# A change to a kernel

A Trainium2 kernel in raw Bass. Each change is traced through the code before it is run; then its result is given, and at the end why.

## The inputs

From the reference program:

~~~python
D_MODEL = 2048
BATCH = 1
SEQ = 256
DEPTH = 1
DEC_BATCH = 8
DEC_SEQ = 16
PAST_LEN = 128
CHUNK = 64
HEAD_DIM = 128
A_HEADS = 8
A_LEFT_CHUNKS = 8
A_WINDOW = A_LEFT_CHUNKS * CHUNK
REL_CLIP = 128
B_HEADS = 8
FOX_QBLOCK = 128
A_WIDTH = A_HEADS * HEAD_DIM
B_WIDTH = B_HEADS * HEAD_DIM
PEER_HEADS = 8
PEER_NKEYS = 128
PEER_EXPERTS = PEER_NKEYS * PEER_NKEYS
PEER_TOPK = 16
PEER_QDIM = 256
PEER_HALF = PEER_QDIM // 2
PEER_TOK_BLOCK = 64
FORGET_BIAS_INIT = 3.0
EPS = 1e-6
IN_SPLITS = (A_WIDTH, A_WIDTH, A_WIDTH, B_WIDTH, B_WIDTH, B_WIDTH, B_HEADS, D_MODEL, D_MODEL)
IN_WIDTH = sum(IN_SPLITS)
ATT_SCALE = HEAD_DIM ** -0.5
kernel_name = "hybrid_stream_chunkband_fox_peer_step"
_drawn_inputs = setup_inputs
def setup_inputs(seed: int = 0) -> dict:
    key = jax.random.key(seed)
    ks = jax.random.split(key, 24)
    nrm = lambda k, shape, scale: jax.random.normal(k, shape, jnp.float32) * scale
    la = min(A_WINDOW, PAST_LEN)
    return {
        "x_prompt": nrm(ks[0], (BATCH, SEQ, D_MODEL), 1.0),
        "x_sample": nrm(ks[1], (DEC_BATCH, DEC_SEQ, D_MODEL), 1.0),
        "cache_a_k": nrm(ks[2], (DEPTH, DEC_BATCH, la, A_HEADS, HEAD_DIM), 1.0),
        "cache_a_v": nrm(ks[3], (DEPTH, DEC_BATCH, la, A_HEADS, HEAD_DIM), 1.0),
        "cache_b_k": nrm(ks[4], (DEPTH, DEC_BATCH, PAST_LEN, B_HEADS, HEAD_DIM), 1.0),
        "cache_b_v": nrm(ks[5], (DEPTH, DEC_BATCH, PAST_LEN, B_HEADS, HEAD_DIM), 1.0),
        "cache_b_lf": jax.nn.log_sigmoid(FORGET_BIAS_INIT + nrm(ks[6], (DEPTH, DEC_BATCH, PAST_LEN, B_HEADS), 1.0)),
        "ln1": 1.0 + nrm(ks[7], (DEPTH, D_MODEL), 0.02),
        "w_in": nrm(ks[8], (DEPTH, D_MODEL, IN_WIDTH), D_MODEL ** -0.5),
        "b_f": FORGET_BIAS_INIT + nrm(ks[9], (DEPTH, B_HEADS), 0.5),
        "qn_a": 1.0 + nrm(ks[10], (DEPTH, HEAD_DIM), 0.02),
        "kn_a": 1.0 + nrm(ks[11], (DEPTH, HEAD_DIM), 0.02),
        "qn_b": 1.0 + nrm(ks[12], (DEPTH, HEAD_DIM), 0.02),
        "kn_b": 1.0 + nrm(ks[13], (DEPTH, HEAD_DIM), 0.02),
        "rel_bias": nrm(ks[14], (DEPTH, A_HEADS, 2 * REL_CLIP + 1), 0.1),
        "w_br_a": nrm(ks[15], (DEPTH, A_WIDTH, D_MODEL), A_WIDTH ** -0.5),
        "w_br_b": nrm(ks[16], (DEPTH, B_WIDTH, D_MODEL), B_WIDTH ** -0.5),
        "w_out": nrm(ks[17], (DEPTH, D_MODEL, D_MODEL), D_MODEL ** -0.5),
        "ln2": 1.0 + nrm(ks[18], (DEPTH, D_MODEL), 0.02),
        "w_pq": nrm(ks[19], (DEPTH, D_MODEL, PEER_HEADS * PEER_QDIM), D_MODEL ** -0.5),
        "sub_keys": nrm(ks[20], (DEPTH, 2, PEER_NKEYS, PEER_HALF), PEER_HALF ** -0.5),
        "peer_u": nrm(ks[21], (DEPTH, PEER_EXPERTS, D_MODEL), D_MODEL ** -0.5),
        "peer_v": nrm(ks[22], (DEPTH, PEER_EXPERTS, D_MODEL), PEER_HEADS ** -0.5),
    }
def setup_inputs(seed=0):
    import zlib
    import numpy as np
    out = dict(_drawn_inputs(seed))
    spreads = {}
    factors = {'ln1': 2.809, 'qn_a': 6.964, 'qn_b': 5.464, 'kn_b': 2.753, 'rel_bias': 3.186, 'ln2': 4.038}
    for name, (base, spread) in spreads.items():
        noise = np.random.default_rng([zlib.crc32(name.encode()), seed]).standard_normal(out[name].shape)
        drawn = base * np.exp(spread * noise) if base else spread * noise
        out[name] = __import__('jax').numpy.asarray(drawn.astype(out[name].dtype))
    for name, factor in factors.items():
        out[name] = (out[name] * factor).astype(out[name].dtype)
    return out
~~~

## The kernel

This version passes the check below. Parts that the changes do not touch are left out, as marked.

~~~python
from contextlib import ExitStack
import concourse.bass as bass
from concourse import mybir
F32 = mybir.dt.float32
U32 = mybir.dt.uint32
U8 = mybir.dt.uint8
ALU = mybir.AluOpType
ACT = mybir.ActivationFunctionType
AX = mybir.AxisListType.X
P = 128
D = 2048
KT = D // P
TT = 3
T = TT * P
CW = 512
HC = CW // P
NCH = D // CW
# ... lines 18 to 23 left out
SQ = P // STREAMS
CHUNK = 64
TOPK = 16
PH = 8
SLOTS = PH * TOPK
TURN = 4
TURNS = SLOTS // TURN
IDX = 4
DC = D // 2
QUAD = 4
QUADS = P // QUAD
UBUF = (8, 6)
STEPS = 9
FEW = TOPK // 2
RANK = 2 * P
# ... lines 39 to 45 stand in the diff
PASS_HALVES = ((1, 1, 2), (4, 1, 2), (4, 1, 2), (4, 1, 2))
OUT_HALVES = (2, 2, 2, 2)
QUERY_HALVES = (2, 2, 0, 0)
HEAD_SLOTS = SLOTS // NCH
CONSTS = 19
EPS = 1e-6
ATT_SCALE = float(P) ** -0.5
MASKED = -1e30
FCOL = 6 * WIDTH
GCOL = FCOL + HEADS
CHUNKS = 6 * GROUPS + 5 * NCH
GATES, OUT, PQ = 6 * GROUPS, 6 * GROUPS + 3 * NCH, 6 * GROUPS + 4 * NCH
class Count:
    def __init__(self, sem, by=1):
        self.sem, self.value, self.by = sem, 0, by
# ... lines 61 to 125 left out
    def after(self, c, s=NP - 1):
# ... lines 127 to 137 left out
class Prompt:
    def __init__(self, sem, urow, vrow, dense, ES):
        self.urow, self.vrow, self.dense = urow, vrow, dense
# ... lines 141 to 149 left out
        self.pair_placed = sem("pair_placed")
        self.act_turned = sem("act_turned")
        self.act_placed = sem("act_placed")
        self.grid_made = sem("grid_made")
        self.apart = sem("apart")
        self.j_hot = sem("j_hot")
        self.i_hot = sem("i_hot")
        self.a_hot = sem("a_hot")
        self.g_done = sem("g_done")
# ... lines 159 to 165 left out
def build(nc, a):
    with ExitStack() as ctx:
        def sb(name, shape, dt=F32):
            return ctx.enter_context(nc.sbuf_tensor(name, shape, dt))
        def sem(name):
            return ctx.enter_context(nc.semaphore(name))
        bigs = sb("bigs", [P, 8 * D])
        bigr = sb("bigr", [P, 9 * D])
        hr = sb("hr", [P, 2 * D])
        yTr = sb("yTr", [P, 2 * D])
        spare = sb("spare", [P, 3 * DC])
        rows = bigs[:, 0:4 * D].rearrange("p (n d) -> p n d", n=4)
        xTs = bigs[:, 4 * D:5 * D].rearrange("p (k n) -> p k n", k=KT)
        yTs = bigs[:, 5 * D:6 * D]
        xn2s = bigs[:, 6 * D:7 * D]
        hs = bigs[:, 7 * D:8 * D]
        wring = bigr[:, 0:4 * D].rearrange("p (a b c) -> p a b c", a=NP, b=KP)
        xTr = bigr[:, 4 * D:6 * D].rearrange("p (k n) -> p k n", k=KT)
        work = bigr[:, 6 * D:9 * D]
        stage = sb("stage", [P, 2, CW])
        normed = sb("normed", [P, 2, CW])
        pwork = sb("pwork", [P, 12 * P])
        fold = sb("fold", [P, 20 * P])
# ... lines 189 to 192 left out
        tri, ntri, stri, triB, ntriB, maskC, maskO = (fold[:, n * P:(n + 1) * P] for n in range(7))
        gains = fold[:, 7 * P:11 * P].rearrange("p (g n) -> p g n", g=4)
        ys = fold[:, 11 * P:13 * P].rearrange("p (w n) -> p w n", w=2)
        clfb = fold[:, 13 * P:17 * P].rearrange("p (j b n) -> p j b n", j=HC, b=STREAMS)
        wf = fold[:, 17 * P:18 * P].rearrange("p (k h) -> p k h", k=KT)
        subT = fold[:, 18 * P:20 * P].rearrange("p (s n) -> p s n", s=2)
# ... lines 199 to 216 left out
        pair = fold[:, 0:4 * P].rearrange("p (t n s) -> p t n s", t=2, n=2)
        pairT = [fold[:, n * P:(n + 2) * P].rearrange("p (n s) -> p n s", n=2) for n in (6, 18)]
        rdots, ractT, gates_r = (fold[:, n * P:(n + 2) * P].rearrange("p (t s) -> p t s", t=2) for n in (8, 12, 14))
        hidx, eidx_r = (fold[:, n * P:(n + 2) * P].bitcast(U32).rearrange("p (t s) -> p t s", t=2) for n in (10, 4))
        iotaP = fold[:, 16 * P:17 * P]
# ... lines 222 to 226 left out
        ps = ctx.enter_context(nc.psum_tensor("ps", [P, 8, CW], F32))
# ... lines 228 to 257 left out
        S = Front(sem, "s", (2,), 0, True)
        R = Front(sem, "r", (0, 1), CHUNKS, False)
        def lay(F, xT, att, y, h, mixed, xn2, prob):
# ... lines 261 to 267 left out
            F.gate = mixed[:, KT * F.tokens:KT * F.tokens + 2 * F.n * CW].rearrange("p (s t c) -> p s t c", s=2, t=F.n)
# ... lines 269 to 273 left out
        lay(S, xTs, hs[:, :], yTs[:, :], hs[:, :].rearrange("p (t d) -> p t d", t=1), work,
            xn2s[:, :].rearrange("p (t d) -> p t d", t=1), pwork)
        lay(R, xTr, hr[:, :], yTr[:, :], hr[:, :].rearrange("p (t d) -> p t d", t=2), work,
            work[:, 0:2 * D].rearrange("p (t d) -> p t d", t=2), pwork)
        ckT = work[:, 0:2 * D].rearrange("p (j b n) -> p j b n", j=HC, b=STREAMS)
        cv = yTr[:, :].rearrange("p (j b n) -> p j b n", j=HC, b=STREAMS)
        biasS = work[:, 2 * D:3 * D].rearrange("p (w h n) -> p w h n", w=2, h=HEADS)
        biasR = work[:, 0:D].rearrange("p (w h n) -> p w h n", w=2, h=HEADS)
        ln2b = spare[:, 0:D]
        S.junk, R.junk = rows[:, 0, :], work[:, 0:D]
        xTs_flat = xTs[:, :, :].rearrange("p k n -> p (k n)")
        xTr_flat = xTr[:, :, :].rearrange("p k n -> p (k n)")
        wflat = wring[:, :, :, :].rearrange("p a b c -> p a (b c)")
        ES = Experts(sem, "s", 2 * SLOTS, TURNS, [rows[:, n, :] for n in (0, 1)],
                     [rows[:, 2, :], rows[:, 3, :], xTs_flat, yTs[:, :]])
# ... lines 289 to 307 stand in the diff
            return k % EACH == DIAG and k < DIAGS * EACH
        dots_order = sorted(range(2 * SLOTS), key=lambda k: k + LATE + 0.5 if diag(k) else k)
        dots_before = {k: at for at, k in enumerate(dots_order)}
        rowT = [wflat[:, n, :].rearrange("p (k n) -> p k n", k=KT) for n in range(2)]
        block = ctx.enter_context(nc.Block())
        @block.sync
        def _(sp):
            def chunk(n, pieces):
                for s, (w, k0, col) in enumerate(pieces):
                    sp.wait_ge(piece_done, NP * n + s + 1)
                    if not isinstance(n, int):
                        sp.sem_inc(sp_turn, 1)
                    src = w[k0 * P:(k0 + KP) * P, bass.ds(col, CW)].rearrange("(k p) c -> p k c", p=P)
                    sp.dma_start(wring[:, s, :, :], src).then_inc(w_loaded[s], 16)
            def full(w, col):
                return [(w, KP * s, col) for s in range(NP)]
            sp.dma_start(ln1s[:, :], a["ln1"]).then_inc(S.xT_loaded, 16)
            sp.dma_start(xTs[:, :, :], a["xTs"].rearrange("p (k n) -> p k n", k=KT)).then_inc(S.xT_loaded, 16)
            for F in (S, R):
                c0 = F.chunk0
                for G in range(2 * GROUPS):
                    br, g = G // GROUPS, G % GROUPS
                    for c in range(3):
                        chunk(c0 + 3 * G + c, full(a["w_in"], (3 * br + c) * WIDTH + g * CW))
                        if F is S and G == 0 and c == 0:
                            sp.dma_start(S.h, a["x"][2 * P:T, :].rearrange("(t p) d -> p t d", p=P)
                                         ).then_inc(S.x_loaded, 16)
                with sp.Fori(0, NCH) as i:
                    n = i * 3 + (c0 + GATES)
                    chunk(n, full(a["w_in"], GCOL + i * CW))
                    chunk(n + 1, full(a["w_in"], GCOL + D + i * CW))
                    chunk(n + 2, [(a["w_br_a"], 0, i * CW), (a["w_br_a"], KP, i * CW),
                                  (a["w_br_b"], 0, i * CW), (a["w_br_b"], KP, i * CW)])
                sp.wait_ge(F.y_copied, 2 * HEADS)
                sp.wait_ge(F.v_stored, 16 * 2 * GROUPS * F.n)
                sp.dma_start(F.h, a["x"][F.tiles[0] * P:(F.tiles[-1] + 1) * P, :].rearrange("(t p) d -> p t d", p=P)
                             ).then_inc(F.x_again, 16)
                with sp.Fori(0, NCH) as i:
                    chunk(i + (c0 + OUT), full(a["w_out"], i * CW))
                with sp.Fori(0, NCH) as i:
                    chunk(i + (c0 + PQ), full(a["w_pq"], i * CW))
            sp.wait_ge(ES.v_free, len(ES.vrow) + SLOTS)
            sp.dma_start(a["y"][2 * P:T, :], hs[:, :]).then_inc(y_stored, 16)
            for i in range(P):
                b = i % VD
                if i == 0:
                    sp.wait_ge(ER.u_free, last_dot(0) + 1)
# ... lines 355 to 361 stand in the diff
            for t in range(2):
                sp.wait_ge(ER.y_summed, 2 * (t + 1))
                sp.wait_ge(ER.v_free, SLOTS * (t + 1))
                sp.dma_start(a["y"][t * P:(t + 1) * P, :], R.h[:, t, :]).then_inc(y_stored, 16)
            sp.wait_ge(y_stored, 16 * TT)
        @block.gpsimd
        def _(pool):
            order = Count(made)
            def link(ins):
                order.inc(ins)
                pool.wait_ge(made, order.value)
            def select(m, keep, base, pattern, rows_by, fill):
                return pool.affine_select(out=m, in_=m, compare_op=keep, fill=fill, base=base, pattern=pattern,
                                          channel_multiplier=rows_by)
# ... lines 376 to 427 left out
            for G in range(2 * GROUPS):
# ... lines 429 to 436 left out
                br, cols = "ab"[G // GROUPS], slice((G % GROUPS) * CW, (G % GROUPS + 1) * CW)
# ... lines 438 to 442 left out
            pool.iota(iotaP, pattern=[[1, P]], base=0, channel_multiplier=0,
                      allow_small_or_imprecise_dtypes=True).then_inc(ER.grid_made, 1)
# ... lines 445 to 450 left out
            def gather(E, table, row, loaded, free, count, col):
                pool.wait_ge(free, count)
                pool.sem_inc(pool_turn, 1)
                pool.indirect_dma_start(row, None, table[:, :], bass.IndirectOffsetOnAxis(ap=col, axis=0)
                                        ).then_inc(loaded, 16)
            def turn(E, tau, at, first=False):
# ... lines 457 to 459 left out
                pool.tensor_copy(idxnow[:, at, :], eidx_s[:, bass.ds(tau * TURN, TURN)]).then_inc(E.idx_now, 1)
                pool.wait_ge(E.idx_now, tau + 1)
                NU, NV = len(E.urow), len(E.vrow)
                for s in range(TURN):
                    gather(E, a["peer_u"], E.urow[s % NU], E.u_loaded[s % NU], E.u_free, tau * TURN + s + 1,
                           idxnow[:, at, s:s + 1])
                    if not first:
                        gather_v(E, tau - 1, (at - 1) % IDX, s)
            def gather_v(E, tau, at, s):
                NV = len(E.vrow)
                gather(E, a["peer_v"], E.vrow[s % NV], E.v_loaded[s % NV], E.v_free, tau * TURN + s + 1,
                       idxnow[:, at, s:s + 1])
# ... lines 472 to 515 left out
        def _(pe):
            mm = pe.matmul
            sk = dict(skip_group_check=True)
            pe.sem_inc(piece_done, NP)
            def part(F, n, s, src, k0, bank, kt=KT):
                pe.wait_ge(w_loaded[s], (n + 1) * 16)
                for k in range(KP):
                    for t in range(F.n):
                        last = mm(ps[:, bank + t, :], src[:, k0 + k, t * P:(t + 1) * P], wring[:, s, k, :],
# ... lines 525 to 529 left out
            def turn_tiles(F, u0, ready, done, read, src):
                for t in range(F.n):
# ... lines 532 to 535 left out
                    for j in range(HC):
                        last = pe.transpose(ps[:, 6 + u % 2, j * P:(j + 1) * P], src(t)[:, j * P:(j + 1) * P],
                                            ident[:, :])
                    last.then_inc(done, 1)
            def group(F, G, fill):
# ... lines 541 to 570 left out
                def scores(j):
# ... lines 572 to 574 left out
                    A = ps[:, 4 + j % 2, :]
                    if F.streams:
                        mm(A[:, 2 * P:3 * P], q_of(j, 0), F.kT[:, j, :], start=True, stop=True, **sk)
                        if br:
                            f = F.lfb[:, 0, j, :]
                            mm(A[:, 2 * P:3 * P], f, ntriB[:, :], start=False, stop=True, **sk)
                            if H == HEADS:
                                mm(A[:, 3 * P:3 * P + HEADS], triB[:, :], lf[:, 2, :], start=False, stop=True, **sk)
                            mm(A[:, 0:2 * P].rearrange("p (m n) -> p m n", m=2),
                               clfb[:, j, :, :].rearrange("p b n -> p (b n)"),
                               stri[:, :].unsqueeze(1).to_broadcast([P, 2, P]), start=False, stop=True, **sk)
                        for g in range(STREAMS // 2):
                            own = slice(2 * SQ * g, 2 * SQ * (g + 1))
                            last = mm(ps[own, 4 + j % 2, 0:2 * P], q_of(j, 0)[:, own],
                                      ckT[:, j, 2 * g:2 * g + 2, :].rearrange("p b n -> p (b n)"),
                                      start=False, stop=True, **sk)
                    else:
                        mm(A[:, 0:P], q_of(j, 0), F.kT[:, j, 0:P], start=True, stop=True, **sk)
                        last = mm(A[:, P:3 * P], q_of(j, 1), F.kT[:, j, :], start=False, stop=True, **sk)
                        f0, f1 = (F.lfb[:, t, j, :] for t in range(2)) if br else (None, None)
                        extra = ((0, f0, ntri), (1, f0, stri), (2, f1, ntri)) if br else ()
                        if H == HEADS:
                            for t in range(2):
                                mm(A[:, 3 * P + t * HEADS:3 * P + (t + 1) * HEADS], tri[:, :], lf[:, t, :],
                                   start=False, stop=True, **sk)
                        for m, left, right in extra:
                            last = mm(A[:, m * P:(m + 1) * P], left[:, :], right[:, :], start=False, stop=True, **sk)
                        if not br:
                            last = mm(A[:, 3 * P:3 * P + 1], ident[:, :], ident[:, 0:1], start=False, stop=True, **sk)
                    last.then_inc(F.s_done, 1)
                def turn_probs(j):
# ... lines 606 to 609 left out
                    for m in range(F.blocks):
                        last = pe.transpose(ps[:, 6, m * P:(m + 1) * P], F.prob[:, j % 2, m * P:(m + 1) * P],
                                            ident[:, :])
                    last.then_inc(F.pt_done, 1)
                def values(j):
# ... lines 615 to 618 left out
                    Y = ps[:, 7, :]
# ... lines 620 to 623 left out
                    if F.streams:
                        pe.wait_ge(cache_loaded[1], 16 * (G + 1))
                        mm(Y[:, 0:P], pt(2), vh(0), start=True, stop=True, **sk)
                        for m in range(2):
                            for g in range(STREAMS // 2):
                                own = slice(2 * SQ * g, 2 * SQ * (g + 1))
                                last = mm(ps[own, 7, 0:P], pt(m)[:, own], cv[:, j, 2 * g + m, :],
                                          start=False, stop=True, **sk)
                    else:
                        mm(Y[:, 0:P], vh(0), pt(0), start=True, stop=True, **sk)
                        mm(Y[:, P:2 * P], vh(0), pt(1), start=False, stop=True, **sk)
                        last = mm(Y[:, P:2 * P], vh(1), pt(2), start=False, stop=True, **sk)
# ... lines 636 to 650 left out
            def turn_y(F, H):
# ... lines 652 to 654 left out
                pe.transpose(ps[:, 3, 0:P], ys[:, H % 2, :], ident[:, :]).then_inc(F.y_turned, 1)
            def forget_gate(F):
                pe.wait_ge(small_loaded, 16 * 8)
                pe.wait_ge(F.biased, HC)
                for t in range(F.n):
                    col = (F.tiles[0] + t) * HEADS
                    for k in range(KT):
                        last = mm(ps[:, 5, col:col + HEADS], F.xT[:, k, t * P:(t + 1) * P], wf[:, k, :],
                                  start=(k == 0), stop=(k == KT - 1))
                last.then_inc(F.f_done, 1)
            def front(F):
# ... lines 666 to 678 left out
                def turn_m(i):
                    for t in range(n):
                        pe.wait_ge(F.mixed, i * n + (t + 1))
                        pe.wait_ge(F.m_placed, i * n + (t + 1))
                        for j in range(HC):
                            last = pe.transpose(ps[:, 6 + t % 2, j * P:(j + 1) * P], stage[:, t, j * P:(j + 1) * P],
# ... lines 685 to 704 left out
                def turn_h(i):
                    for t in range(n):
# ... lines 707 to 710 left out
                        for j in range(HC):
                            last = pe.transpose(ps[:, 6 + u % 2, j * P:(j + 1) * P], stage[:, t, j * P:(j + 1) * P],
# ... lines 713 to 728 left out
                def keys(i):
                    for t in range(n):
# ... lines 731 to 734 left out
                        for j in range(HC):
                            last = mm(ps[:, 4 + u % 2, j * P:(j + 1) * P], F.pqT[:, j, t * P:(t + 1) * P],
                                      subT[:, j % 2, :], start=(j == 0), stop=True, **sk)
                        last.then_inc(F.key_done, 1)
                def turn_pq(i):
                    turn_tiles(F, n * i, F.pq_read, F.pq_turned, F.pq_placed, lambda t: stage[:, t, :])
# ... lines 741 to 754 left out
                keys(NCH - 1)
            def turn_pair(t):
                pe.wait_ge(picked, NCH * (t + 2))
                for n in range(2):
                    last = pe.transpose(ps[:, 6, (2 * t + n) * P:(2 * t + n + 1) * P], pair[:, t, n, :], ident[:, :])
                last.then_inc(ER.pair_turned, 1)
            def turn_acts(t):
                pe.wait_ge(ER.acts_ready, t + 1)
                pe.transpose(ps[:, 7, t * P:(t + 1) * P], gates[t], ident[:, :]).then_inc(ER.act_turned, 1)
            def scatter(t):
                for q in range(QUADS):
                    g = QUADS * t + q
                    b = g % 2
                    pe.wait_ge(ER.i_hot, g + 1)
                    pe.wait_ge(ER.a_hot, g + 1)
# ... lines 770 to 776 stand in the diff
                pe.wait_ge(ER.g_placed, 2 * QUADS)
                for i in range(P):
# ... lines 779 to 786 stand in the diff
                k = m * EACH + DIAG
                pe.wait_ge(ER.u_loaded[ring(k)], landed(k))
                for s in range(NP):
                    if m:
                        pe.wait_ge(ER.rows_placed, NP * (m - 1) + s + 1)
                    for j in range(KP):
                        d = (KP * s + j) * P
                        last = pe.transpose(ps[:, s, j * P:(j + 1) * P], ER.urow[ring(k)][:, d:d + P], ident[:, :])
                    last.then_inc(ER.rows_turned, 1)
                if m >= 2:
                    pe.wait_ge(ER.u_free, dots_before[k - 2 * EACH] + 1)
                for s in range(NP):
                    pe.wait_ge(ER.rows_placed, NP * m + s + 1)
                    for j in range(KP):
                        last = mm(ps[:, 4 + m % 2, 0:P], rowT[m % 2][:, KP * s + j, :], xTr[:, KP * s + j, 0:P],
# ... lines 802 to 811 left out
            dense()
        @block.scalar
        def _(act):
# ... lines 815 to 834 left out
            def log_sigmoid(F):
                z, w = lfw[:, 0, F.own, :], lfw[:, 1, F.own, :]
                act.wait_ge(F.z_ready, 1)
                act.activation(w, z, ACT.Abs).then_inc(F.z_steps, 1)
                act.wait_ge(F.z_steps, 1)
                act.activation(w, w, ACT.Exp, scale=-1.0).then_inc(F.z_steps, 1)
                act.wait_ge(F.z_steps, 2)
                act.activation(w, w, ACT.Ln, bias=1.0).then_inc(F.z_steps, 1)
            def front(F, experts):
                n, t0 = F.n, F.tiles[0]
                def blocks(bank):
                    return ps[:, bank, :].rearrange("p (j n) -> p j n", j=HC)
# ... lines 847 to 851 left out
                def scale(t):
                    return rstd[:, 0, t0 + t:t0 + t + 1]
                def place_y(H):
                    act.wait_ge(F.y_turned, H + 1)
                    act.activation(F.yT[:, H // HEADS, H % HEADS, :], ps[:, 3, 0:P], ACT.Copy).then_inc(F.y_copied, 1)
                for G in range(2 * GROUPS):
                    H0, br, cols = HC * G, "ab"[G // GROUPS], slice((G % GROUPS) * CW, (G % GROUPS + 1) * CW)
                    for c in range(2):
                        act.wait_ge(piece_done, F.after(3 * G + c))
                        for t in range(n):
# ... lines 862 to 864 left out
                            act.activation(stage[:, t, :], ps[:, 2 * c + t, :], ACT.Copy, scale=scale(t)
# ... lines 866 to 878 left out
                    for t in range(n):
                        act.activation(F.v[:, t, :], ps[:, F.v_bank + t, :], ACT.Copy, scale=scale(t)).then_inc(F.proj_read, 1)
# ... lines 881 to 893 left out
                    def exps(j):
                        act.wait_ge(F.max_ready, H0 + j + 1)
                        for w, (m, k) in enumerate(F.segments):
                            x = F.prob[:, j % 2, m * P:(m + k) * P]
                            last = act.activation(x, x, ACT.Exp, bias=nmax[:, j % 2, w:w + 1],
                                                  accum_out=rowsum[:, j % 2, w:w + 1])
                        last.then_inc(F.exp_done, 1)
                    def copy_probs(j):
                        act.wait_ge(F.pt_done, H0 + j + 1)
                        act.activation(F.probT[:, j % 2, :], ps[:, 6, 0:F.blocks * P], ACT.Copy
                                       ).then_inc(F.pt_copied, 1)
                    def copy_y(j):
                        H = H0 + j
                        act.wait_ge(F.y_done, H + 1)
                        if F.streams:
                            if H >= 2:
                                act.wait_ge(F.y_turned, H - 1)
                            act.activation(ys[:, H % 2, :], ps[:, 7, 0:P], ACT.Copy).then_inc(F.y_read, 1)
                        else:
                            act.activation(F.yT[:, H // HEADS, H % HEADS, :], ps[:, 7, 0:F.tokens], ACT.Copy
# ... lines 914 to 936 left out
                for i in range(NCH):
                    for s in range(2):
# ... lines 939 to 941 left out
                        for t in range(n):
                            act.activation(F.gate[:, s, t, :], ps[:, 2 * s + t, :], ACT.Sigmoid, scale=scale(t)
# ... lines 944 to 983 left out
                for i in range(NCH):
                    act.wait_ge(piece_done, F.after(PQ + i))
                    for t in range(n):
# ... lines 987 to 989 left out
                        act.activation(stage[:, t, :], ps[:, 2 * (i % 2) + t, :], ACT.Copy,
                                       scale=rstd[:, 1, t0 + t:t0 + t + 1]).then_inc(F.pq_read, 1)
# ... lines 992 to 1010 left out
            def place_pair(t):
                act.wait_ge(ER.pair_turned, t + 1)
                act.activation(pairT[t], ps[:, 6, 2 * t * P:(2 * t + 2) * P].rearrange("p (n t) -> p n t", n=2),
                               ACT.Copy).then_inc(ER.pair_placed, 1)
            def distances(q):
                b = q % 2
                if q >= 2:
                    act.wait_ge(ER.a_hot, q - 1)
                    act.wait_ge(ER.g_done, q - 1)
                for w, hot in ((1, hot_j), (0, hot_i)):
                    for n in range(QUAD):
                        last = act.activation(hot[:, b, n, :], iotaP, ACT.Abs, scale=-1.0,
                                              bias=pairT[0][:, w, q * QUAD + n:q * QUAD + n + 1])
                last.then_inc(ER.apart, 1)
            def hots(q):
                b = q % 2
                act.wait_ge(ER.apart, q + 1)
                act.activation(hot_j[:, b, :, :], hot_j[:, b, :, :], ACT.Relu, scale=-1.0, bias=1.0
                               ).then_inc(ER.j_hot, 1)
                act.activation(hot_i[:, b, :, :], hot_i[:, b, :, :], ACT.Relu, scale=-1.0, bias=1.0
                               ).then_inc(ER.i_hot, 1)
            def scaled(t, q):
                g = QUADS * t + q
# ... lines 1034 to 1040 stand in the diff
                last.then_inc(ER.a_hot, 1)
            def early_distances(q):
                if q >= 2:
                    act.wait_ge(ER.j_hot, QUADS + q - 1)
                for n in range(QUAD):
                    last = act.activation(hot_i[:, q % 2, n, :], iotaP, ACT.Abs, scale=-1.0,
                                          bias=pairT[1][:, 1, q * QUAD + n:q * QUAD + n + 1])
                last.then_inc(ER.apart, 1)
            def early_hot(q):
# ... lines 1050 to 1055 stand in the diff
                act.wait_ge(ER.act_turned, t + 1)
                act.activation(ractT[:, t, :], ps[:, 7, t * P:(t + 1) * P], ACT.Copy).then_inc(ER.act_placed, 1)
                act.wait_ge(ER.act_placed, t + 1)
# ... lines 1059 to 1065 stand in the diff
                if m >= 2:
                    act.wait_ge(ER.diag_done, m - 1)
                for s in range(NP):
                    act.wait_ge(ER.rows_turned, NP * m + s + 1)
                    act.activation(rowT[m % 2][:, KP * s:KP * (s + 1), :],
                                   ps[:, s, :].rearrange("p (j n) -> p j n", j=KP), ACT.Copy).then_inc(ER.rows_placed, 1)
            act.wait_ge(piece_done, R.after(PQ + NCH - 1))
            for m in range(DIAGS):
                place_rows(m)
            gate_exps(1)
            place_pair(0)
            prompt_gelu(0)
            act.wait_ge(y_stored, 16)
            act.wait_ge(ER.pair_placed, 1)
            act.wait_ge(ER.grid_made, 1)
            distances(0)
            hots(0)
            scaled(0, 0)
            for q in range(QUADS):
                if q + 1 < QUADS:
                    distances(q + 1)
                    hots(q + 1)
                    scaled(0, q + 1)
                place_table(0, q)
            gate_exps(2)
# ... lines 1091 to 1100 stand in the diff
                if q + 1 < QUADS:
                    scaled(1, q + 1)
                place_table(1, q)
        @block.vector
        def _(dve):
            order, roots = Count(dve_order), Count(root_done)
            def step(ins):
                order.inc(ins)
            def settle():
                dve.wait_ge(dve_order, order.value)
            def link(ins):
                step(ins)
                settle()
            def root(dst, src, work_, width):
                link(dve.tensor_scalar(src, src, 1.0 / width, EPS, ALU.mult, ALU.add))
# ... lines 1116 to 1122 left out
            def prepare(F):
# ... lines 1124 to 1135 left out
                root(rstd[:, 0, F.own], ssq[:, 0, F.own], nwork[:, F.own], D)
                dve.sem_inc(F.rstd_ready, 1)
            def forget_gate(F):
                dve.wait_ge(F.f_done, 1)
                for t in F.tiles:
                    dve.scalar_tensor_tensor(lfw[:, 0, t, :], ps[:, 5, t * HEADS:(t + 1) * HEADS],
# ... lines 1142 to 1147 left out
            def front(F, experts, between=None):
                n, t0 = F.n, F.tiles[0]
                for G in range(2 * GROUPS):
                    br, g, H0 = G // GROUPS, G % GROUPS, HC * G
                    for c in range(2):
                        for t in range(n):
# ... lines 1154 to 1161 left out
                            link(dve.tensor_tensor(normed[:, t, :], stage[:, t, :], stage[:, t, :], ALU.mult))
# ... lines 1163 to 1165 left out
                        for t in range(n):
                            for j in range(HC):
                                blk = slice(j * P, (j + 1) * P)
                                last = dve.scalar_tensor_tensor(normed[:, t, blk], stage[:, t, blk],
# ... lines 1170 to 1172 left out
                        if c and br:
                            dve.wait_ge(F.lf_ready, 1)
                            for j in range(HC):
                                h = HC * g + j
                                for t in range(n):
                                    last = dve.tensor_copy(F.lfb[:, t, j, :],
                                                           lf[:, t0 + t, h:h + 1].to_broadcast([P, P]))
                                if F.streams:
                                    last = dve.tensor_copy(clfb[:, j, :, :],
                                                           clf[:, h, :].unsqueeze(2).to_broadcast([P, STREAMS, SQ]))
# ... lines 1183 to 1186 left out
                    def bias(j):
# ... lines 1188 to 1191 left out
                        A, X = ps[:, 4 + j % 2, :], F.prob[:, j % 2, :]
# ... lines 1193 to 1196 left out
                        if H == HEADS and F.streams:
                            link(dve.tensor_copy(crow[:, 0:HEADS], A[:, 3 * P:3 * P + HEADS]))
                            link(dve.tensor_tensor(two(crow[:, HEADS:]), crow[:, 0:HEADS].unsqueeze(1).to_broadcast([P, 2, HEADS]),
                                                   other[:, :].unsqueeze(2).to_broadcast([P, 2, HEADS]), ALU.add))
# ... lines 1201 to 1212 left out
                        elif F.streams:
                            step(dve.tensor_tensor(two(X[:, 0:2 * P]), two(A[:, 0:2 * P]),
                                                   two(crow[:, HEADS:])[:, :, h:h + 1].to_broadcast([P, 2, P]), ALU.add))
# ... lines 1216 to 1239 left out
                    bias(0)
                    bias(1)
# ... lines 1242 to 1244 left out
                    bias(2)
                    norm(2)
                    experts(HALVES[G][3])
                    bias(3)
# ... lines 1249 to 1252 left out
                for i in range(NCH):
                    experts(PASS_HALVES[i][0])
                    for s in range(2):
                        dve.wait_ge(piece_done, i * (3 * NP) + F.after(GATES + 2, 2 * s + 1))
                        for t in range(n):
                            dve.tensor_tensor(F.gate[:, s, t, :], ps[:, 2 * s + t, :], F.gate[:, s, t, :], ALU.mult
# ... lines 1259 to 1261 left out
                    for t in range(n):
                        dve.wait_ge(F.prod_ready, i * (2 * n) + 2 * n)
                        dve.wait_ge(F.m_placed, i * n + t + 1)
                        dve.tensor_tensor(stage[:, t, :], F.gate[:, 0, t, :], F.gate[:, 1, t, :], ALU.add
# ... lines 1266 to 1268 left out
                for i in range(NCH):
                    dve.wait_ge(piece_done, F.after(OUT + i))
                    for t in range(n):
                        ht = F.h[:, t, i * CW:(i + 1) * CW]
                        step(dve.tensor_tensor(ht, ps[:, 2 * (i % 2) + t, :], ht, ALU.add))
                    settle()
                    dve.wait_ge(ln2_loaded, 16)
                    for t in range(n):
                        if i:
                            dve.wait_ge(F.n_turned, n * (i - 1) + t + 1)
                        cols = slice(i * CW, (i + 1) * CW)
                        dve.tensor_tensor(stage[:, t, :], F.h[:, t, cols], ln2b[:, cols], ALU.mult).then_inc(F.h_ready, 1)
# ... lines 1281 to 1283 left out
                root(rstd[:, 1, t0:t0 + n], ssq[:, 1, t0:t0 + n], nwork[:, t0:t0 + n], D)
# ... lines 1285 to 1304 left out
            def pick(F, k, scratch, parts):
# ... lines 1306 to 1318 left out
                def sums(i):
                    def run():
                        both = kval[:, per * i:per * (i + 1), :].rearrange("p (h s) k -> p h s k", s=2)
                        step(dve.tensor_tensor(cand[:, :, 0:TOPK], both[:, :, 0, 0:1].to_broadcast([P, ph, TOPK]),
                                               both[:, :, 1, :], ALU.add))
                        step(dve.tensor_tensor(cand[:, :, TOPK:CANDS].rearrange("p h (i j) -> p h i j", j=FEW),
                                               both[:, :, 0, 1:TOPK].unsqueeze(3).to_broadcast([P, ph, TOPK - 1, FEW]),
                                               both[:, :, 1, 0:FEW].unsqueeze(2).to_broadcast([P, ph, TOPK - 1, FEW]),
# ... lines 1327 to 1335 left out
                def places(i):
                    def run():
# ... lines 1338 to 1340 left out
                        if i == parts - 1:
                            link(dve.tensor_copy(bmax[:, :], best[:, :, 0]))
                            dve.tensor_tensor(best, best, bmax[:, :].unsqueeze(2).to_broadcast([P, PH, TOPK]),
# ... lines 1344 to 1348 left out
                        step(dve.tensor_scalar(upper[:, slots], cij[:, 0, slots], float(RANK), float(FEW * RANK), ALU.is_equal,
# ... lines 1350 to 1352 left out
                        step(dve.tensor_tensor(numbered[:, :, 1:], both,
                                               ranks[:, 1:].unsqueeze(1).to_broadcast([P, ph, 2 * TOPK]),
# ... lines 1355 to 1359 left out
                def lookup(i, half):
                    def run():
                        slots = slice(ph * i * TOPK, ph * (i + 1) * TOPK)
                        n, width = ph * TOPK, TOPK + 1 - half
                        apart = room[:, 0:n * width]
                        link(dve.tensor_tensor(apart.rearrange("p (h k i) -> p h k i", h=ph, k=TOPK),
                                               ranked[half].unsqueeze(2).to_broadcast([P, ph, TOPK, width]),
                                               cij[:, half, slots].rearrange("p (h k) -> p h k", h=ph)
                                               .unsqueeze(3).to_broadcast([P, ph, TOPK, width]), ALU.bitwise_xor))
                        found = cijf[:, half, slots] if F.streams else pair[:, t, half, slots]
                        link(dve.tensor_reduce(found, apart.rearrange("p (s i) -> p s i", i=width), AX, ALU.min))
# ... lines 1371 to 1384 left out
                def finish():
# ... lines 1386 to 1388 left out
                    last = dve.tensor_tensor(best, best, bsum[:, :].unsqueeze(2).to_broadcast([P, PH, TOPK]), ALU.mult)
# ... lines 1390 to 1435 left out
            stages = pick(S, 0, work[:, D:D + DC], NCH)
            for i in range(NCH):
                for _ in range(STEPS):
                    stages.pop(0)()
                stream_turns(PICK_HALVES[i])
            stages.pop()()
            dve.sem_inc(ES.v_free, NV - NV // 2)
            stages = pick(R, 1, spare[:, D:D + DC], NCH)
            def pick_steps(count):
                for _ in range(count):
                    stages.pop(0)()
# ... lines 1447 to 1449 left out
            finish_first = stages.pop()
            def diagonal(k):
                m = k // EACH
                dve.wait_ge(ER.diag_done, m + 1)
                dve.scalar_tensor_tensor(stage[:, 0, (m % 2) * P:(m % 2 + 1) * P], ps[:, 4 + m % 2, 0:P],
                                         rstd[:, 1, 0:1], ident[:, :], ALU.mult, ALU.mult,
                                         accum_out=rdots[:, 0, k:k + 1]).then_inc(ER.u_free, 1)
            def dot(k):
                t, s = divmod(k, SLOTS)
                u = ring(k)
                dve.wait_ge(ER.u_loaded[u], landed(k))
                dve.scalar_tensor_tensor(ER.urow[u], ER.urow[u], 1.0, R.xn2[:, t, :], ALU.mult, ALU.mult,
                                         accum_out=rdots[:, t, s:s + 1]).then_inc(ER.u_free, 1)
            def prompt_acts(t):
# ... lines 1464 to 1479 stand in the diff
                h = R.h[:, t, DC:D]
                dve.wait_ge(ER.v_loaded[v], 16 * (k // VBUF + 1))
                if k:
                    dve.wait_ge(ER.v_free, k)
                dve.scalar_tensor_tensor(h, ER.vrow[v], gates[t][:, s:s + 1], h, ALU.mult, ALU.add
                                         ).then_inc(ER.v_free, 1)
            stages += pick(R, 2, spare[:, D:D + DC], NCH)
            for at, k in enumerate(dots_order):
                if diag(k):
                    diagonal(k)
                else:
                    dot(k)
                if k == SLOTS + 1:
# ... lines 1493 to 1513 stand in the diff
            for t in range(2):
                for c in range(2):
                    ht = R.h[:, t, c * CW:(c + 1) * CW]
                    dve.tensor_tensor(ht, ps[:, 2 * t + c, :], ht, ALU.add).then_inc(ER.y_summed, 1)
def kernel(x_prompt, x_sample, cache_a_k, cache_a_v, cache_b_k, cache_b_v, cache_b_lf, ln1, w_in, b_f,
           qn_a, kn_a, qn_b, kn_b, rel_bias, w_br_a, w_br_b, w_out, ln2, w_pq, sub_keys, peer_u, peer_v):
    import numpy as np
    import concourse.bacc as bacc
    from concourse.bass_utils import run_bass_kernel_spmd
    def tidy(z):
        return np.ascontiguousarray(z)
    x = np.concatenate([np.asarray(x_prompt)[0], np.asarray(x_sample).reshape(P, D)], axis=0)
    w_in0 = np.asarray(w_in)[0]
    table = np.asarray(rel_bias)[0]
    q, k = np.arange(P)[:, None], np.arange(P)[None, :]
    def spread(distance):
        return tidy(table[:, np.clip(distance, -P, P) + P].transpose(1, 0, 2).reshape(P, HEADS * P))
# ... lines 1531 to 1555 left out
    outs = {"y": (T, D), "k_a": (T, WIDTH), "v_a": (T, WIDTH), "k_b": (T, WIDTH), "v_b": (T, WIDTH), "lf": (T, HEADS)}
    nc = bacc.Bacc("TRN2", target_bir_lowering=False, num_devices=1)
    arrays, aps = {}, {}
    for name, z in ins.items():
        arrays[f"in_{name}"] = np.ascontiguousarray(z)
        aps[name] = nc.dram_tensor(f"in_{name}", z.shape, F32, kind="ExternalInput").ap()
    for name, shape in outs.items():
        aps[name] = nc.dram_tensor(f"out_{name}", shape, F32, kind="ExternalOutput").ap()
    build(nc, aps)
    r = run_bass_kernel_spmd(nc, [arrays], core_ids=[0]).results[0]
    got = {name: np.asarray(r[f"out_{name}"]) for name in outs}
    S = TT * P - P
# ... lines 1568 to 1572 left out
    return (got["y"][:S].reshape(1, S, D), got["y"][S:].reshape(STREAMS, SQ, D),
# ... lines 1574 to 1576 left out
~~~

## The check

Each version is built for the chip and then run in the instruction-level simulator with its race detector on. The run must end, and the outputs must be finite and agree with the reference within bounds. A version can fail by a data race, a semaphore race, a deadlock, NaN or inf, wrong values, a read of memory that it has not written, or a refusal by the build. The simulator fills memory that was never written with NaN and refuses most reads of bytes that still belong to an earlier tile. The race detector takes semaphore waits and drains, with what follows from them, as order. Queue order serves between TensorE's matmuls and transposes, except in the row-tile case below; on another engine it does not order a compute instruction's write after an earlier compute instruction's read, whatever the distance. It also counts as data races, when nothing orders them, two engines on one PSUM bank and 32-partition quadrant, reads included; two matmuls from different row tiles of one tiling mode into one bank and quadrant; and two Pool instructions in which different Q7 cores both read or both write the same 16 partitions, the cores being counted from each operand's start partition. A wait on an engine's compute instruction covers its earlier compute instructions. Most reads of SBUF or PSUM bytes last written under another tensor's name are refused, padding included.

## Change 1, to the kernel above

~~~diff
--- before.py
+++ after.py
@@ -39,7 +39,7 @@
 CANDS = TOPK + (TOPK - 1) * FEW
 VBUF = 5
 VD = 4
-EARLY = 16
+ROWS = 8
 DIAG, EACH, DIAGS, LATE = 3, 4, 29, 7
 HALVES = ((2, 1, 2, 1, 1), (1, 1, 2, 1, 1), (1, 1, 2, 1, 1), (1, 2, 2, 1, 0))
 PICK_HALVES = (0, 1, 1, 0)
@@ -289,19 +289,27 @@
         ER = Prompt(sem, [spare[:, 0:D], work[:, 2 * D:3 * D]] + ES.urow + ES.vrow + [wflat[:, n, :] for n in range(NP)],
                     [yTr[:, n * DC:(n + 1) * DC] for n in range(4)] + [work[:, 2 * D + DC:3 * D]],
                     [spare[:, n * DC:(n + 1) * DC] for n in range(2)] + [work[:, 2 * D:2 * D + DC], spare[:, 2 * DC:]], ES)
-        table = [bigs[:, :].rearrange("p (i t) -> p i t", t=P), bigr[:, 0:8 * D].rearrange("p (i t) -> p i t", t=P)]
+        table = [bigs[:, :].rearrange("p (i t) -> p i t", t=P), bigr[:, 0:8 * D].rearrange("p (h i t) -> p h i t", h=2, i=P)]
         hot_j = stage[:, :, :].rearrange("p b (q n) -> p b q n", q=QUAD)
         hot_i = normed[:, :, :].rearrange("p b (q n) -> p b q n", q=QUAD)
         early_j = [at.bitcast(U8).rearrange("p (b q n) -> p b q n", q=QUAD, n=P)[:, b, :, :]
-                   for at in (stage[:, :, :].rearrange("p b c -> p (b c)"), spare[:, 2 * DC:]) for b in range(EARLY // 2)]
+                   for at in (spare[:, 2 * DC:], xTr_flat[:, 0:DC], stage[:, :, :].rearrange("p b c -> p (b c)"),
+                              fold[:, 0:2 * P], fold[:, 6 * P:8 * P], fold[:, 4 * P:5 * P], fold[:, 8 * P:9 * P],
+                              fold[:, 12 * P:13 * P], fold[:, 17 * P:18 * P])
+                   for b in range(at.shape[1] // P)]
+        early_i = [hot_i[:, b, :, :] for b in range(2)] + [
+            xTr_flat[:, DC + b * CW:DC + (b + 1) * CW].rearrange("p (q n) -> p q n", q=QUAD) for b in range(ROWS - 2)]
         hot_a = [at[:, 0:2 * CW].rearrange("p (b q n) -> p b q n", b=2, q=QUAD) for at in (xTr_flat, pwork)]
         def ring(k):
             t, n = divmod(k, SLOTS)
             return n % UBUF[0] if t == 0 else (0, 1, 8, 9, 10, 11)[n % UBUF[1]]
         def landed(k):
             return ER.u_base[ring(k)] + 16 * sum(ring(m) == ring(k) for m in range(k + 1))
-        def j_slot(q):
-            return early_j[q if q < EARLY else q % (EARLY // 2)]
+        def i_slot(t, q):
+            return early_i[q % ROWS if t and q < 2 * ROWS else q % 2]
+        def cells(t, q):
+            n = QUADS // 2
+            return table[1][:, q // n, :, q % n * QUAD:(q % n + 1) * QUAD] if t else table[0][:, :, q * QUAD:(q + 1) * QUAD]
         def last_dot(u, end=2 * SLOTS):
             return max(m for m in range(end) if ring(m) == u)
         def diag(k):
@@ -355,7 +363,7 @@
                 elif i == 2:
                     sp.wait_ge(ER.u_free, last_dot(1) + 1)
                 elif i == 3:
-                    sp.wait_ge(ER.a_hot, QUADS + EARLY)
+                    sp.wait_ge(ER.a_hot, QUADS + 2 * QUAD)
                 elif i >= VD:
                     sp.wait_ge(ER.d_done, i - VD + 1)
                 sp.dma_start(ER.dense[b], a["peer_v"][i * P:(i + 1) * P, 0:DC]).then_inc(ER.d_loaded[b], 16)
@@ -770,7 +778,7 @@
                     if g >= 2:
                         pe.wait_ge(ER.g_placed, g - 1)
                     for n in range(QUAD):
-                        last = mm(ps[:, 4 + b, n * P:(n + 1) * P], hot_a[t][:, b, n, :], hot_i[:, b, n, :],
+                        last = mm(ps[:, 4 + b, n * P:(n + 1) * P], hot_a[t][:, b, n, :], i_slot(t, q)[:, n, :],
                                   start=(n == 0), stop=True, **sk)
                     last.then_inc(ER.g_done, 1)
             def dense():
@@ -779,8 +787,9 @@
                     b = i % VD
                     pe.wait_ge(ER.d_loaded[b], 16 * (i // VD + 1))
                     for t in range(2):
+                        at = table[1][:, :, i, :] if t else table[0][:, i, :]
                         for c in range(2):
-                            last = mm(ps[:, 2 * t + c, :], table[t][:, i, :], ER.dense[b][:, c * CW:(c + 1) * CW],
+                            last = mm(ps[:, 2 * t + c, :], at, ER.dense[b][:, c * CW:(c + 1) * CW],
                                       start=(i == 0), stop=(i == P - 1))
                     last.then_inc(ER.d_done, 1)
             def row_dots(m):
@@ -1034,7 +1043,7 @@
                 act.wait_ge(ER.j_hot, g + 1)
                 if t:
                     act.wait_ge(ER.g_done, g - 1)
-                hot = j_slot(q) if t else hot_j[:, g % 2, :, :]
+                hot = early_j[q] if t else hot_j[:, g % 2, :, :]
                 for n in range(QUAD):
                     last = act.activation(hot_a[t][:, g % 2, n, :], hot[:, n, :], ACT.Copy,
                                           scale=ractT[:, t, q * QUAD + n:q * QUAD + n + 1])
@@ -1050,6 +1059,16 @@
                 act.wait_ge(ER.apart, QUADS + q + 1)
                 act.activation(early_j[q], hot_i[:, q % 2, :, :], ACT.Relu, scale=-1.0, bias=1.0
                                ).then_inc(ER.j_hot, 1)
+            def row_distances(q):
+                if q < 2:
+                    act.wait_ge(ER.j_hot, 2 * QUADS - 1 + q)
+                for n in range(QUAD):
+                    last = act.activation(early_i[q][:, n, :], iotaP, ACT.Abs, scale=-1.0,
+                                          bias=pairT[1][:, 0, q * QUAD + n:q * QUAD + n + 1])
+                last.then_inc(ER.apart, 1)
+            def row_hot(q):
+                act.wait_ge(ER.apart, 2 * QUADS + q + 1)
+                act.activation(early_i[q], early_i[q], ACT.Relu, scale=-1.0, bias=1.0).then_inc(ER.i_hot, 1)
             def prompt_gelu(t):
                 act.wait_ge(ER.u_free, SLOTS * (t + 1))
                 act.activation(rdots[:, t, :], rdots[:, t, :], ACT.Gelu).then_inc(ER.gelu_done, 1)
@@ -1059,7 +1078,7 @@
             def place_table(t, q):
                 g = QUADS * t + q
                 act.wait_ge(ER.g_done, g + 1)
-                act.activation(table[t][:, :, q * QUAD:(q + 1) * QUAD],
+                act.activation(cells(t, q),
                                ps[:, 4 + g % 2, :].rearrange("p (t i) -> p i t", t=QUAD), ACT.Copy
                                ).then_inc(ER.g_placed, 1)
             def place_rows(m):
@@ -1091,10 +1110,15 @@
             place_pair(1)
             act.wait_ge(ER.pair_placed, 2)
             early_distances(0)
-            for q in range(EARLY):
-                if q + 1 < EARLY:
+            for q in range(QUADS):
+                if q + 1 < QUADS:
                     early_distances(q + 1)
                 early_hot(q)
+            row_distances(0)
+            for q in range(ROWS):
+                if q + 1 < ROWS:
+                    row_distances(q + 1)
+                row_hot(q)
             prompt_gelu(1)
             scaled(1, 0)
             for q in range(QUADS):
@@ -1464,16 +1488,10 @@
                 dve.wait_ge(ER.gelu_done, t + 1)
                 dve.tensor_tensor(gates[t], rdots[:, t, :], gates[t], ALU.mult).then_inc(ER.acts_ready, 1)
             def hots(q):
-                g = QUADS + q
-                b = g % 2
-                grid = iotaP[:, :].unsqueeze(1).to_broadcast([P, QUAD, P])
-                def column(n):
-                    return pairT[1][:, n, q * QUAD:(q + 1) * QUAD].unsqueeze(2).to_broadcast([P, QUAD, P])
-                if q >= EARLY:
-                    dve.wait_ge(ER.a_hot, g - (EARLY if q < EARLY + EARLY // 2 else EARLY // 2) + 1)
-                    dve.tensor_tensor(j_slot(q), column(1), grid, ALU.is_equal).then_inc(ER.j_hot, 1)
-                dve.wait_ge(ER.g_done, g - 1)
-                dve.tensor_tensor(hot_i[:, b, :, :], column(0), grid, ALU.is_equal).then_inc(ER.i_hot, 1)
+                dve.wait_ge(ER.g_done, QUADS + q + 1 - (ROWS if q < 2 * ROWS + 2 else 2))
+                dve.tensor_tensor(i_slot(1, q),
+                                  pairT[1][:, 0, q * QUAD:(q + 1) * QUAD].unsqueeze(2).to_broadcast([P, QUAD, P]),
+                                  iotaP[:, :].unsqueeze(1).to_broadcast([P, QUAD, P]), ALU.is_equal).then_inc(ER.i_hot, 1)
             def add_half(k):
                 t, s = divmod(k, SLOTS)
                 v = k % VBUF
@@ -1493,21 +1511,21 @@
                     finish_first()
                     prompt_acts(0)
                 if k == 2 * SLOTS - UBUF[1]:
-                    dve.wait_ge(ER.pair_placed, 2)
-                    dve.wait_ge(ER.grid_made, 1)
-                    dve.wait_ge(ER.j_hot, QUADS + EARLY)
-                    dve.wait_ge(ER.i_hot, QUADS)
-                    for q in range(2):
-                        hots(q)
+                    for stage_ in stages:
+                        stage_()
+                    del stages[:]
                 if (at % 8 in (2, 5, 7) if at < DIAGS * EACH else at % 6 == 5) and len(stages) > 1:
                     stages.pop(0)()
-            for stage_ in stages:
-                stage_()
             prompt_acts(1)
+            dve.wait_ge(ER.pair_placed, 2)
+            dve.wait_ge(ER.grid_made, 1)
+            dve.wait_ge(ER.i_hot, QUADS + ROWS)
             for q in range(QUADS):
-                if q >= 2:
+                if q >= 2 * ROWS + 2:
                     hots(q)
                 add_half(q)
+                if 2 <= q < ROWS + 4:
+                    hots(q + ROWS - 2)
             for k in range(QUADS, 2 * SLOTS):
                 add_half(k)
             dve.wait_ge(ER.d_done, P)
~~~

### Trace

1. Hunks in order:
- Constants: `EARLY = 16` becomes `ROWS = 8`.
- Layout: `table[1]` becomes `[P, h=2, i=128, t=64]` on `bigr[:, 0:8D]`. `early_j` grows over `spare`, `xTr_flat`, `stage` and six `fold` pieces. `early_i`, `i_slot` and `cells` are new, and `j_slot` is gone.
- SP: the load into dense buffer 3 waits `a_hot` at 32+8=40 instead of 48.
- PE: `scatter` reads `i_slot(t, q)`; `dense` reads `table[1][:, :, i, :]`.
- ACT: `scaled` reads `early_j[q]`; `row_distances` and `row_hot` are added; `place_table` writes `cells`; 32 early hots are made, then 8 row hots.
- DVE: `hots(q)` makes only rows, with new waits; the leftover stages move to k=250; the add loop issues `hots` ahead.

2. Slot count. A slot is 4·128 bytes, which is 128 fp32 columns. `spare[:, 2*DC:]` gives 8, `xTr_flat[:, 0:DC]` 8, `stage` 8, the two 2P pieces of `fold` 2+2, and the four single pieces 4. The sum is 32 = QUADS, so `early_j[31]` exists. `early_i` has 2 + 6 slots; the last ends at 1024 + 6·512 = 4096 = 2D, the exact end of `xTr_flat`.

3. Who still needs the new `early_j` bytes? ACT writes them after `place_table(0, 31)`, which waited `g_done` 32, and after `pair_placed` 2.
- `xTr_flat[:, 0:DC]` holds `hot_a[0]`, which PE reads through g=31. `g_done` 32 covers that, as well as the earlier `row_dots` reads of `xTr`.
- `stage` holds `hot_j`, read by `scaled(0, 31)`. PE waited `a_hot` 32 before g=31, so `g_done` 32 covers it too.
- `fold` 0:2P is `pair[:, 0]`, read by `turn_pair(0)`; `place_pair(0)` waited `pair_turned` 1.
- `fold` 6P:8P is `pairT[0]`, last read by `distances(31)`; `hots(31)` waited `apart` 32.
- `fold` 12P is `ractT[:, 0]`, read only by `scaled(0, ·)`, again behind `g_done` 32.
- `fold` 8P is `rdots[:, 0]`, read by DVE in `prompt_acts(0)`. Its `acts_ready` precedes `act_turned` 1, on which ACT waited.

4. Does `fold` 4P:5P, which is `eidx_r[:, 0]`, still feed gathers? The tile-0 u rows are complete once `u_free` reaches 128. Diagonals are displaced by at most 7.5, and the last is k=115, so the first 128 entries of `dots_order` are exactly k<128. `prompt_gelu(0)` waits that. Half rows of `peer_v` need doubled indices, which the separate `hidx` at 10P:12P fits; the Pool lines that use it are left out. `fold` 17P is `wf`, whose printed last reader is the forget gate; aliases in the unprinted layout lines cannot be checked.

5. `spare[:, 2*DC:]` equals `spare[:, D:D+DC]`, the scratch of `pick(R, 2, …)`. Can moved stages write it late? `place_pair(1)` waits `pair_turned` 2, hence `picked` 12, so the lookups are through before ACT writes. Only a tail such as `finish` may remain, and its printed line touches `best` and `bsum`. `urow[0]` is `spare[:, 0:D]` and is disjoint.

6. Table 1 overlays `wring` (0:4D), `xTr` (4D:6D) and 2D of `work`. Does `place_table(1, q)` destroy live hots? Half h=0 serves q<16 and spans 128·64 = 8192 = 4D columns, exactly `wring`, which `prompt_gelu(1)` freed through `u_free` 256. At q=16 the write enters `xTr` after `g_done` 49. By then PE has passed g=48, so `a_hot` 49 was met and `scaled(1, 15)` has finished reading `early_j[15]`; PE's reads of row slots in `xTr` ended at g=47. `scaled(1, 17)` reads `stage`. The overlay is safe.

7. Token order: column h·64+t with h=q//16 and t=(q%16)·4+n equals 4q+n, the old order. The destination of `cells` is [P, 128, 4], matching the rearranged PSUM source. The new stationary operand is [P, 2, 64] with steps 8192 and 1: 128 columns, partitions from dim 0, step within 16 bits. The Trainium skill states that an operand is a start address with step/count pairs in a 4-D layout, which admits this. Whether the builder's matmul demands a flat free dimension is not shown.

8. ACT counts. The early apart values run 33 to 64; `early_hot(31)` waits 64. `row_distances(0)` waits `j_hot` 63, meaning `early_hot(30)` has read `hot_i[0]`; `row_distances(1)` waits 64 for slot 1. `row_hot(0)` waits `apart` 65 and `row_hot(7)` waits 72, the total 32+32+8. The in-place Relu follows its own wait.

9. `i_hot` now has two incrementers: ACT from 33 to 40, then DVE. DVE issues its first only after `dve.wait_ge(ER.i_hot, QUADS + ROWS)`, that is 40. PE's waits 33 to 40 can therefore be met by ACT alone, and 41 upward by DVE in sequence. No semaphore race follows.

10. DVE loop. `hots(q)` for q≥18 comes from the first branch; add trips 2 to 11 issue 8 to 17. Every row 8 to 31 is made once.
- q=8: slot 0, wait 33+8−8=33, so g=32, the reader of row 0, is done.
- q=15: slot 7, wait 40, after g=39.
- q=16: slot 0 again, wait 41, after g=40 (row 8).
- q=17: wait 42, slot 1, after row 9.
- q=18: slot 0, wait 32+19−2=49, after g=48 (row 16).
- q=31: wait 62, after g=61 (row 29).
Each slot's previous reader is covered, including the earlier writes that PE itself waited on.

11. Deadlock? `hots(8)` needs g=32, which needs `a_hot` 33 from `scaled(1, 0)`, behind `act_turned` 2; `prompt_acts(1)` precedes it in DVE order. At trip 18, g=48 needs `i_hot` 49, given by `hots(16)` on trip 10. The early hots on ACT need nothing from the DVE add loop. The moved `finish` at k=250 needs `gate_exps(2)`, which sits after table 0 on ACT; table 0 rests on `prompt_acts(0)` at k=129. Its pick inputs lie earlier in DVE order. No cycle appears.

12. Removed waits: `pair_placed`, `grid_made` and `i_hot` reappear before the first `hots`. The old `j_hot` wait guarded the early `hot_i` halves, which are now protected by `i_hot` 40; DVE writes of column hots no longer exist. Dense buffer 3 covers only `early_j[0..7]`, whose last reader `scaled(1, 7)` raises `a_hot` to 32+8=40, matching SP's wait.

13. Weighing: the riskiest new access is the table half written over `xTr`, closed by `act.wait_ge(ER.g_done, g + 1)` at q=16. What remains is the split stationary operand and unprinted aliases of `fold`; neither shows a fault. The forecast is a pass.

Verdict before the run: it passes the check (chance of passing: 82 in 100).

### Result

The version was refused by the build.

~~~text
AssertionError: matmul: the stationary operand (lhsT) lowers to [[18432, 128], [8192, 2], [1, 64]], which must be a [K, M] pattern with exactly one free dimension (got 3 dims including the partition dim); slice or rearrange lhsT so its free dims merge (the compiler back end: "RHS AP can only have one free dimension")
  line 1582, in kernel: build(nc, aps)
  line 523, in build: @block.tensor
  line 821, in _: dense()
  line 792, in dense: last = mm(ps[:, 2 * t + c, :], at, ER.dense[b][:, c * CW:(c + 1) * CW],
~~~

## Trying a fix

The builder refuses `at` in `dense`: partition pair [18432, 128], then [8192, 2] and [1, 64]. The change's layout `p (h i t) -> p h i t` puts the two token halves 128·64 = 8192 columns apart, so `table[1][:, :, i, :]` has two free dimensions that cannot merge; a stationary operand may have one. Step 7 left that limit open. The repair tried here wants one constant step over all 128 tokens while `place_table(1, q)` for q<16 stays in `wring`. Token-major storage gives both: token t, row i at column 128t+i, hence step 128 for `dense`, and 512 columns per q, so q<16 fills 0:8192. The old layout would write live `xTr` slots early; two 64-column matmuls would add accumulation groups. `dense` and `cells` are the printed uses of the split view; both change.

~~~diff
--- before.py
+++ after.py
@@ -290,5 +290,5 @@
                     [yTr[:, n * DC:(n + 1) * DC] for n in range(4)] + [work[:, 2 * D + DC:3 * D]],
                     [spare[:, n * DC:(n + 1) * DC] for n in range(2)] + [work[:, 2 * D:2 * D + DC], spare[:, 2 * DC:]], ES)
-        table = [bigs[:, :].rearrange("p (i t) -> p i t", t=P), bigr[:, 0:8 * D].rearrange("p (h i t) -> p h i t", h=2, i=P)]
+        table = [bigs[:, :].rearrange("p (i t) -> p i t", t=P), bigr[:, 0:8 * D].rearrange("p (t i) -> p i t", t=P)]
         hot_j = stage[:, :, :].rearrange("p b (q n) -> p b q n", q=QUAD)
         hot_i = normed[:, :, :].rearrange("p b (q n) -> p b q n", q=QUAD)
@@ -309,6 +309,5 @@
             return early_i[q % ROWS if t and q < 2 * ROWS else q % 2]
         def cells(t, q):
-            n = QUADS // 2
-            return table[1][:, q // n, :, q % n * QUAD:(q % n + 1) * QUAD] if t else table[0][:, :, q * QUAD:(q + 1) * QUAD]
+            return table[t][:, :, q * QUAD:(q + 1) * QUAD]
         def last_dot(u, end=2 * SLOTS):
             return max(m for m in range(end) if ring(m) == u)
@@ -788,5 +787,5 @@
                     pe.wait_ge(ER.d_loaded[b], 16 * (i // VD + 1))
                     for t in range(2):
-                        at = table[1][:, :, i, :] if t else table[0][:, i, :]
+                        at = table[t][:, i, :]
                         for c in range(2):
                             last = mm(ps[:, 2 * t + c, :], at, ER.dense[b][:, c * CW:(c + 1) * CW],
~~~

The operand becomes one free dimension, 128 elements at step 128. `cells` still has shape [P, 128, 4], matching the PSUM source. Each q≥16 writes 512 columns inside the 4D:8D range that the split layout already used, after the same `g_done` wait, so no new overlap arises. The new risk is a strided stationary operand, which the message does not forbid. Unprinted `fold` aliases and the ACT and DVE blocks, built after the refusal, may still hide a fault. Chance of passing: 83 in 100.

The patched version passed the check.

The run confirms that the builder accepts a stationary operand with one free dimension at step 128, and the check passes; the patched version was not run on a chip. The patch cures the fault for the check. It gives up the unit step along tokens and the two-half view, but keeps 32 early column slots, the row slots and the overlap. The three hunks were tested together, none alone. The printed code shows no other place to mend.

## Why change 1 failed

The deciding rule comes from the message: a matmul's stationary operand must be a `[K, M]` pattern with exactly one free dimension. The Trainium skill speaks of a general 4-D operand layout and reports a stationary read with a later row step; the message is narrower for this operand. Before the change, `table[t][:, i, :]` took one row of a two-axis view, so a single free dimension remained and the rule was met.

On a chip. The build refuses this version, so no program exists and nothing reaches a chip.

The trace in hindsight. Step 7 went wrong. It worked out the shape and steps correctly, then let the general 4-D layout admit them: "which admits this". That layout describes what an operand's encoding can hold, and does not settle what one operand of one instruction may use. The step itself noted that the builder's demand "is not shown", and step 13 listed the split operand as a remainder, yet named the write over `xTr` as the riskiest access and forecast a pass.

The printed code carried a hint. `hot_a[t][:, b, n, :]`, `rowT[m % 2][:, KP * s + j, :]` and the `.rearrange("p b n -> p (b n)")` on `clfb` in the left operand all leave one free dimension. The new `at` was the only printed left operand whose two free dimensions could not merge.

The recounts in steps 2, 8, 10 and 12 hold. The column ranges of step 6, `wring` for q<16 and 4D:8D from q=16, stand in the patched version too.

To carry over. When a layout change splits the stationary operand of a matmul without a DoubleRow `perf_mode`, write out its steps and counts and check that the free dims merge into one, since the builder refuses any other pattern there. A general operand layout does not settle it.
